# A change to a kernel

A Trainium2 kernel in raw Bass. Each change is traced through the code before it is run; then its result is given, and at the end why.

## The inputs

From the reference program:

~~~python
D_MODEL = 1024
BATCH = 1
SEQ = 512
DEPTH = 1
CHUNK = 64
MIX_WIDTH = D_MODEL
CONV_W = MIX_WIDTH // 2
LRU_W = MIX_WIDTH - CONV_W
N_CONV_HEADS = 8
N_LRU_HEADS = 8
CONV_HD = CONV_W // N_CONV_HEADS
LRU_HD = LRU_W // N_LRU_HEADS
SHORT_CONV_K = 3
LRU_CONV_K = 4
LRU_C = 8.0
N_IN = 3 * CONV_W + 2 * LRU_W
PEER_HEADS = 8
PEER_TOPK = 16
N_KEYS = 128
N_EXPERTS = N_KEYS * N_KEYS
PEER_DK = 128
PEER_DK_HALF = PEER_DK // 2
PEER_BLOCK = 128
EPS = 1e-6
MIX_WIDTH_2 = D_MODEL
MOBA_WIDTH = MIX_WIDTH_2 // 2
MOBA_HEAD_DIM = 64
MOBA_HEADS = MOBA_WIDTH // MOBA_HEAD_DIM
MOBA_BLOCK = 256
MOBA_TOPK = 3
QUERY_CHUNK = 128
GDN_WIDTH = MIX_WIDTH_2 - MOBA_WIDTH
GDN_HEAD_DIM = 128
GDN_HEADS = GDN_WIDTH // GDN_HEAD_DIM
GDN_CONV = 4
GDN_CHUNK = 64
IN_SPLITS = (MOBA_WIDTH,) * 4 + (GDN_WIDTH,) * 4 + (GDN_HEADS, GDN_HEADS)
IN_WIDTH = sum(IN_SPLITS)
RMS_EPS = 1e-6
NEG_INF = -1e30
_drawn_inputs = setup_inputs
def setup_inputs(seed=0):
    out = dict(first_inputs(seed))
    for name, value in second_inputs(seed + 1).items():
        if name != "x":
            out[name + "_2"] = value
    return out
def setup_inputs(seed=0):
    import zlib
    import numpy as np
    out = dict(_drawn_inputs(seed))
    spreads = {}
    factors = {'norm1_g': 3.989, 'b_r': 8.0, 'b_i': 8.0, 'gn_a': 7.615, 'gn_b': 7.588, 'norm2_g': 5.241}
    for name, (base, spread) in spreads.items():
        noise = np.random.default_rng([zlib.crc32(name.encode()), seed]).standard_normal(out[name].shape)
        drawn = base * np.exp(spread * noise) if base else spread * noise
        out[name] = __import__('jax').numpy.asarray(drawn.astype(out[name].dtype))
    for name, factor in factors.items():
        out[name] = (out[name] * factor).astype(out[name].dtype)
    return out
~~~

## The kernel

This version passes the check below. Parts that the changes do not touch are left out, as marked.

~~~python
from contextlib import ExitStack
import concourse.bass as bass
from concourse import mybir
P = 128
D = 1024
KC = D // P
T = 512
TB = T // P
F32 = mybir.dt.float32
F32R = mybir.dt.float32r
U32 = mybir.dt.uint32
ALU = mybir.AluOpType
ACT = mybir.ActivationFunctionType
AX_X = mybir.AxisListType.X
EPS = 1e-6
HEADS = 8
TOPK = 16
N_KEYS = 128
LOWEST = -3.0e38
RAW = 4
SPLIT = 2
U_IN = 0
U_OUT = U_IN + 20
U_Q = U_OUT + 8
U_EU = U_Q + 8
U_EV = U_EU + N_KEYS
U_IN2 = U_EV + N_KEYS
U_OUT2 = U_IN2 + 32
U_END = U_OUT2 + 8
QUAD = 4
WT = 32
GROUP = 4
ONEHOT = 16
TOK_PER_UNIT = 8
COLS = {}
_n = 0
for _name, _k in (("n1", 8), ("n2", 8), ("fin", 8), ("pre2", 8), ("post2", 8), ("gn", 8),
                  ("cbb", 4), ("br", 4), ("bi", 4), ("lam", 4), ("gdn", 1),
                  ("caw", 12), ("cbw", 16), ("c2w", 48), ("bada", 48), ("c", 8), ("alog", 4), ("dtb", 4)):
    COLS[_name] = _n
    _n += _k
N_COLS = _n
GH = 4
LEVELS = 7
MH = 8
def second_block_steps():
    steps = []
    slots = iter(range(MH * TB + 4))
    def attend():
        i = next(slots, None)
        if i is None:
            return
        if i >= 4:
            steps.append(("pv", i - 4))
        if 3 <= i < MH * TB + 3:
            steps.append(("turn", i - 3))
        if i < MH * TB:
            steps.append(("logits", i))
        if 1 <= i <= MH * TB:
            steps.append(("probs", i - 1))
    for w in range(28):
        if 1 <= w <= 12:
            steps.append(("tanh", w - 1))
        if 12 <= w < 20:
            steps.append(("square", w - 12))
        steps.append(("unit", w))
        if w <= 12:
            steps.append(("conv", w))
        if 12 <= w < 20:
            steps.append(("sum", w - 12))
        if w == 13:
            steps.append(("rates", 0))
        if w == 14:
            steps.append(("rates_turned", 0))
        if w == 16:
            steps.append(("cumulate", 0))
        if 13 <= w <= 20:
            steps.append(("scale", w - 13))
        if w >= 20 and w % 2 == 0:
            steps.append(("rows", w // 2 - 10))
        if w >= 20 and w % 2 == 1:
            steps.append(("products", w // 2 - 10))
            steps.append(("decay", w // 2 - 10))
    fill = 28
    steps += [("mask", 0, 0), ("mask", 0, 1)]
    for level in range(LEVELS):
        for what, tb in (("M", 0), ("M", 1), ("X", 0), ("M", 2), ("X", 1), ("M", 3), ("X", 2), ("X", 3)):
            if what == "X":
                if fill < 32:
                    steps.append(("unit", fill))
                elif fill == 32:
                    steps += [("values", q) for q in range(TB)]
                    attend()
                else:
                    attend()
                fill += 1
            steps.append((what, level, tb))
            if what == "M" and 4 * level + tb + 2 < 4 * LEVELS:
                steps.append(("mask", level + (tb + 2) // 4, (tb + 2) % 4))
    for tb in range(TB):
        steps.append(("tokens", tb))
        attend()
        steps.append(("solve", tb))
    for tb in range(TB):
        steps.append(("read", tb))
        attend()
        steps.append(("scan", tb))
    for h in range(GH):
        steps += [("gsquare", h), ("gsum", h)]
        if h:
            steps.append(("gout", h - 1))
        attend()
    steps.append(("gout", GH - 1))
    for i in slots:
        raise AssertionError("the attention is not over")
    for c in range(KC):
        steps.append(("unit", 32 + c))
        if c:
            steps.append(("msum", c - 1))
    steps.append(("msum", KC - 1))
    return steps
STEPS2 = second_block_steps()
JOBS, READERS = {}, []
def _jobs():
    def job(name, readers=1):
        JOBS[name] = len(READERS)
        READERS.append(readers)
    for st in STEPS2:
        kind, n = st[0], st[1:]
# ... lines 130 to 164 left out
    def __init__(self, eng, sem):
        self.eng, self.sem, self.n, self.at = eng, sem, 0, None
    def post(self, ins):
        ins.then_inc(self.sem, 1)
        self.n += 1
        return self.n
    def wait(self):
        self.eng.wait_ge(self.sem, self.n if self.at is None else self.at + self.n)
    def link(self, ins):
        self.post(ins)
        self.wait()
def build(nc, A, out):
    with ExitStack() as ctx:
        def sb(name, shape, dt=F32):
            return ctx.enter_context(nc.sbuf_tensor(name, shape, dt))
        def sem(name):
            return ctx.enter_context(nc.semaphore(name))
        PS = ctx.enter_context(nc.psum_tensor("PS", [P, 8, 512], F32))
# ... lines 183 to 195 left out
        ARENA = 31136
        arena = sb("arena", [P, ARENA])
# ... lines 198 to 212 left out
        def col(name, c=0, n=1):
            return cols[:, COLS[name] + c:COLS[name] + c + n]
# ... lines 215 to 246 left out
        S = region("S", 0, TB * HEADS * 2, N_KEYS)
# ... lines 248 to 268 left out
        craw = region("craw", 14336, 2, 512)
        cv = region("cv", 0, 12, T)
        th2 = region("th2", 6144, 2, T)
        AT = region("AT", 6144, TB, 512)
        IT = region("IT", 8192, TB, 512)
# ... lines 274 to 276 left out
        AO = region("AO", 15360, 2, 512)
        KBd = region("KBd", 16384, 1, 512)[:, 0, :]
        KB = raw[:, 0, :].rearrange("p (a b) -> p a b", a=2)
        VB = raw[:, 1, :].rearrange("p (a b) -> p a b", a=2)
# ... lines 281 to 285 left out
        ND = region("ND", 29080, 1, 512)[:, 0, :]
# ... lines 287 to 291 left out
        L = region("L", 22528, 3, 512)
        PT = [region("PT0", 24064, 1, 512)[:, 0, :], region("PT1", 30616, 1, 512)[:, 0, :]]
# ... lines 294 to 300 left out
        def cols2(at, n):
            return small2[:, at:at + n]
# ... lines 303 to 313 left out
        def h4(ap):
            return ap.rearrange("p (h n) -> p h n", h=GH)
        def dram(name, shape):
            return nc.dram_tensor(name, shape, F32).ap()
# ... lines 318 to 395 left out
        conv_done = sem("conv_done")
        th_ready = sem("th_ready")
        cv_ready = sem("cv_ready")
        norm_ready = sem("norm_ready")
        ba_sb = sem("ba_sb")
        ba_row = sem("ba_row")
# ... lines 402 to 432 left out
        def bank(*name):
            return 2 + JOBS[name] % 4
        def wait_full(eng, *name):
            n = JOBS[name]
            eng.wait_ge(bank_full[n % 4], n // 4 + 1)
        def wait_free(eng, *name):
            n = JOBS[name]
            if n >= 4:
                eng.wait_ge(bank_free[n % 4], sum(READERS[n % 4:n:4]))
        def unit_bank(n):
            return n % 4 if n < 12 else n % 2
        def made(n):
            return n + 1 if n < 8 else n - 7 if n < 24 else n - 15
        def freed_by(name):
            n = JOBS[name]
            return sum(READERS[n % 4:n + 1:4])
        def full(ins, *name):
            ins.then_inc(bank_full[JOBS[name] % 4], 1)
        def freed(ins, *name):
            ins.then_inc(bank_free[JOBS[name] % 4], 1)
        block = ctx.enter_context(nc.Block())
        NQ = N_KEYS // QUAD
        ADA_AFTER = {3: 4, 5: 5, U_OUT + 1: 6, U_OUT + 2: 7, U_OUT + 3: 8, U_OUT + 4: 9, U_Q + 2: 10, U_Q + 4: 11}
        Y_ORDER = (0, 1, 4, 5, 6, 2, 7, 3)
        Y_SQUARE = (11, 14, 15, 16, 17, 18, 19, 20)
        Y_SUM = (12, 15, 16, 17, 18, 19, 20, 20)
        Y_SCALE = (13, 16, 17, 18, 19, 20, 20, 20)
        X_ORDER = (6, 7, 0, 1, 2, 3, 4, 5)
        GATES = 5
        N1 = 48
        N2 = N1 + T // TOK_PER_UNIT
        def z_of(u):
            if u < 4:
                return "xr", u
            if u < 8:
                return "gr", u - 4
            return ("xa", "gc", "gb")[(u - 8) % 3], (u - 8) // 3
        @block.sync
        def _(sp_):
            def unit(u, src):
                if u >= RAW:
                    sp_.wait_ge(lo_split, u - RAW + 1)
                sp_.dma_start(raw[:, u % RAW, :], src).then_inc(raw_in[u % RAW], 16)
            def ada_half(h):
                for i in (2 * h, 2 * h + 1):
                    if i >= 4:
                        sp_.wait_ge(ada_used, i - 3)
                    sp_.dma_start(ada_w[:, i % 4, :], A["w_ada"][h][:, 2048 * (i % 2):2048 * (i % 2) + 2048]
                                  ).then_inc(ada_in[i % 4], 16)
# ... lines 482 to 497 left out
            for u in range(RAW, 20):
                unit(u, A["w_in"][u])
                if u in (12, 14):
                    ada_half(u // 2)
            for u in range(U_OUT, U_Q):
                unit(u, A["w_out"][u - U_OUT])
                if u - U_OUT in (4, 5):
                    ada_half(4 + u - U_OUT)
            for u in range(U_Q, U_EU):
                unit(u, A["w_q"][u - U_Q])
                if u - U_Q in (2, 3):
                    ada_half(8 + u - U_Q)
            sp_.wait_ge(pool_made, 3)
            for c in range(2):
                sp_.dma_start(keys[64 * c:64 * c + 64, :, P * c:P * c + P], A["keys"][c]).then_inc(keys_in, 16)
            def quad(i, b):
                sp_.dma_start(gate_q[:, b, :], gates_d[i].rearrange("a p c n -> (a p) (c n)") if not isinstance(i, int)
                              else gates_d[i].rearrange("p c n -> p (c n)")).then_inc(gq_in[b], 16)
                sp_.dma_start(gel_q[:, b, :], gel_d[i].rearrange("a p c n -> (a p) (c n)") if not isinstance(i, int)
                              else gel_d[i].rearrange("p c n -> p (c n)")).then_inc(eq_in[b], 16)
            def expert_u(first, r):
                for k in range(RAW):
                    sp_.wait_ge(lo_split, r * RAW + (U_EU + first + k - RAW + 1))
                    sp_.dma_start(raw[:, k, :], A["expert_u"][bass.ds(r * RAW + (first + k), 1)].rearrange(
                        "a p n -> (a p) n")).then_inc(raw_in[k], 16)
# ... lines 523 to 546 left out
            for w in range(32):
                unit(U_IN2 + w, A["w_in2"][w])
            for w in range(8):
                if w == 2:
                    sp_.wait_ge(pv_done, MH * TB)
                    sp_.wait_ge(wu_ready, TB)
                unit(U_OUT2 + w, A["w_out2"][w])
            for c in range(KC):
                sp_.wait_ge(out_ready, c + 1)
                sp_.dma_start(out[c * P:(c + 1) * P, :], xres[:, c, :]).then_inc(done_out, 16)
            sp_.wait_ge(done_out, 16 * KC)
        @block.gpsimd
        def _(pool):
            chain = Chain(pool, pool_chain)
            chain.post(pool.memset(small[:, 0:8], EPS))
            chain.post(pool.memset(ones[:, :], 1.0))
            chain.post(pool.memset(ident[:, :], 0.0))
            chain.post(pool.memset(upper[:, :], 1.0))
            chain.post(pool.memset(halves[:, :], 1.0))
            chain.post(pool.memset(bd_r[:, :, :], 0.0))
            chain.post(pool.memset(bd_i[:, :, :], 0.0))
            for m in range(4):
                chain.post(pool.memset(xrp[:, m, 0:4], 0.0))
            for b in range(2):
                chain.post(pool.memset(pc[:, b, 0:4], 0.0))
            chain.post(pool.iota(iota_i[:, :], [[1, P]], base=0, channel_multiplier=0))
            chain.wait()
            chain.post(pool.tensor_copy(iota[:, :], iota_i[:, :]))
            chain.post(pool.affine_select(out=ident[:, :], in_=ident[:, :], compare_op=ALU.not_equal, fill=1.0,
                                          base=0, pattern=[[-1, P]], channel_multiplier=1))
            chain.post(pool.affine_select(out=upper[:, :], in_=upper[:, :], compare_op=ALU.is_ge, fill=0.0,
                                          base=0, pattern=[[1, P]], channel_multiplier=-1))
            chain.post(pool.affine_select(out=halves[:, 0:64], in_=halves[:, 0:64], compare_op=ALU.is_ge, fill=0.0,
                                          base=63, pattern=[[0, 64]], channel_multiplier=-1))
            chain.post(pool.affine_select(out=halves[:, 64:128], in_=halves[:, 64:128], compare_op=ALU.is_ge, fill=0.0,
                                          base=-64, pattern=[[0, 64]], channel_multiplier=1))
            chain.wait()
            pool.nop().then_inc(pool_made, 2)
            def lower(u, k, r=None):
                at = (lambda v: v) if r is None else (lambda v: r + v)
                pool.wait_ge(hi_split, at(u + 1))
                pool.tensor_tensor(w_lo[:, k % SPLIT, :], raw[:, k % RAW, :], w_hi[:, k % SPLIT, :].bitcast(F32),
                                   ALU.subtract).then_inc(lo_split, 1)
            for u in range(U_Q):
                lower(u, u)
            pool.wait_ge(y_ready, 8)
            pool.wait_ge(ahi_ready, 17)
            pool.memset(keys[:, :, :], 0.0).then_inc(pool_made, 1)
            for u in range(U_Q, U_EU):
                lower(u, u)
            chain.link(pool.iota(iota_i[:, :], [[1, P]], base=0, channel_multiplier=-1))
            for n in range(4):
                chain.post(pool.tensor_copy(ND[:, n * P:(n + 1) * P], iota_i[:, :]))
            chain.wait()
            for n in range(3):
                chain.post(pool.tensor_scalar(ND[:, n * P:(n + 1) * P], ND[:, n * P:(n + 1) * P],
                                              float(P * (n - 3)), 0.0, ALU.add, ALU.add))
            chain.post(pool.affine_select(out=ND[:, 384:512], in_=ND[:, 384:512], compare_op=ALU.is_ge, fill=-1.0e32,
                                          base=0, pattern=[[-1, P]], channel_multiplier=1))
            chain.link(pool.memset(masks[:, :, :], 0.0))
            for n in range(LEVELS):
                b = 1 << n
                odd = masks[:, n, :].rearrange("p (m e r) -> p m e r", e=2, r=b)[:, :, 1, :]
                chain.link(pool.memset(odd, 1.0))
                chain.link(pool.affine_select(out=odd, in_=odd, compare_op=ALU.is_ge, fill=0.0, base=0,
                                              pattern=[[-2 * b, P // (2 * b)], [0, b]], channel_multiplier=1))
                chain.link(pool.affine_select(out=odd, in_=odd, compare_op=ALU.is_ge, fill=0.0, base=b - 1,
                                              pattern=[[2 * b, P // (2 * b)], [0, b]], channel_multiplier=-1))
            pool.nop().then_inc(pool_made, 1)
            with pool.Fori(0, (U_IN2 - U_EU) // RAW) as r:
                for k in range(RAW):
                    lower(U_EU + k, k, r * RAW)
            for u in range(U_IN2, U_IN2 + SPLIT):
                lower(u, u)
            for st in STEPS2:
                kind, n, tb = st[0], st[1], st[-1]
                if kind == "unit" and U_IN2 + n + SPLIT < U_END:
                    lower(U_IN2 + n + SPLIT, n + SPLIT)
                    if 2 <= n < 10:
                        if n == 2:
                            pool.wait_ge(rinv_ready, 11)
                            pool.wait_ge(alo_ready, 32)
                            pool.wait_ge(sq_ready, 32)
                        pool.tensor_tensor(xres[:, n - 2, :], xres[:, n - 2, :], rinv, ALU.mult).then_inc(x1_ready, 1)
                if kind == "mask":
                    if n == 0 and tb == 0:
                        pool.wait_ge(at_ready, TB)
                        pool.wait_ge(pool_made, 4)
                    if n or tb >= 2:
                        wait_full(pool, "m", *((n, tb - 2) if tb >= 2 else (n - 1, tb + 2)))
                    pool.tensor_tensor(h4(AO[:, tb % 2, :]), h4(AT[:, tb, :]),
                                       masks[:, n, :].unsqueeze(1).to_broadcast([P, GH, P]), ALU.mult).then_inc(ao_ready, 1)
        @block.tensor
        def _(pe):
            def linear(u, k, bank, r=None, split=None, order=range(KC), between=None):
                pe.wait_ge(lo_split, u + 1 if r is None else r + (u + 1))
                for i, c in enumerate(order):
                    if split is not None:
                        pe.wait_ge(alo_ready, split + i + 1)
                    for n, (w, x) in enumerate(((w_hi, act_hi), (w_lo, act_hi), (w_hi, act_lo))):
                        mm = pe.matmul(PS[:, bank, :], w[:, k % SPLIT, c * P:(c + 1) * P], x[:, c, :],
                                       start=(i == 0 and n == 0), stop=(i == KC - 1 and n == 2))
                    if between:
                        between(i, c)
                mm.then_inc(unit_done, 1)
            def squares(first, count, index, mat):
                for c in range(count):
                    square_sum(first, c, count, index, mat)
            def square_sum(first, c, count, index, mat):
                if index >= 2 and c == 0:
                    pe.wait_ge(rms_ready, index - 1)
                pe.wait_ge(sq_ready, first + c + 1)
                mm = pe.matmul(PS[:, 6 + index % 2, :], mat[:, :], sq[:, (first + c) % 2, :],
                               start=(c == 0), stop=(c == count - 1))
                mm.then_inc(sq_used, 1)
                if c == count - 1:
                    pe.wait_ge(sq_used, first + count)
                    pe.nop().then_inc(sum_ready, 1)
            def ada_half(h):
                pe.wait_ge(ada_acc, h + 1)
                for n in range(4):
                    mm = pe.matmul(PS[:, 5, 4 * h + n:4 * h + n + 1], acc[:, h % 2, n * P:(n + 1) * P], ones[:, 0:1],
                                   start=True, stop=True)
                mm.then_inc(ada_done, 1)
# ... lines 671 to 717 left out
            for c in range(8):
                if c < 3:
                    pe.wait_ge(x_ready, 8)
                else:
                    pe.wait_ge(q_sb, c - 2)
                linear(U_Q + c, U_Q + c, (U_Q + c) % 3, split=16 if c == 0 else None)
                if U_Q + c in ADA_AFTER:
                    ada_half(ADA_AFTER[U_Q + c])
            pe.wait_ge(q_sb, 8)
            pe.wait_ge(keys_in, 32)
# ... lines 728 to 736 left out
            for k in range(2):
                linear(U_EU + k, k, k)
            with pe.Fori(0, (N1 - 2) // 2) as r:
                for k in range(2):
                    pe.wait_ge(gelu_done, r * 2 + (k + 1))
                    linear(U_EU + 2 + k, k, k, r * 2)
            for tb in range(TB):
                pe.wait_ge(routed_ready, tb + 1)
# ... lines 745 to 749 left out
            def gate_group(g, k, r=None, first=False):
                at = (lambda v: v) if r is None else (lambda v: r + v)
                if not first:
                    pe.wait_ge(gate_sb, at(g - 3))
                pe.wait_ge(hot_ready, at(g + 1))
                for t in range(GROUP):
                    s = (GROUP * k + t) % ONEHOT
                    mm = pe.matmul(PS[:, 2 + k % 4, t * P:(t + 1) * P], hot_i[:, s, :], hot_j[:, s, :],
                                   start=True, stop=True)
                mm.then_inc(gate_ps, 1)
            def both(k, r_u, r_g, first=False):
                at = N1 + k
                pe.wait_ge(gelu_done, at - 1 if r_u is None else r_u + (at - 1))
                linear(U_EU + at, k, k % 2, r_u)
                for g in (2 * k, 2 * k + 1):
                    gate_group(g, g, r_g, first and g < 4)
# ... lines 766 to 770 left out
            with pe.Fori(0, (N_KEYS - N2) // 2) as r:
                for k in range(2):
                    pe.wait_ge(gelu_done, r * 2 + (N2 + k - 1))
                    linear(U_EU + N2 + k, k, k, r * 2)
            def experts(b, k, r=None, start=False, stop=False):
                at = (lambda v: v) if r is None else (lambda v: r + v)
                pe.wait_ge(lo_split, at(U_EV + b + 1))
                pe.wait_ge(clo_ready, at(b + 1))
                for c in range(KC):
                    for n, (w, x) in enumerate(((w_hi, act_hi), (w_lo, act_hi), (w_hi, act_lo))):
                        mm = pe.matmul(PS[:, c, :], w[:, k % SPLIT, c * P:(c + 1) * P], x[:, k % 2, :],
                                       start=(start and n == 0), stop=(stop and n == 2), skip_group_check=True)
                mm.then_inc(unit_done, 1)
# ... lines 784 to 793 left out
            def heads(name, lhs, rhs, at=None):
                b = bank(*name)
                wait_free(pe, *name)
                for h in range(GH):
                    mm = pe.matmul(PS[:, b, h * P:(h + 1) * P], lhs(h), rhs(h), start=True, stop=True)
                full(mm, *name)
            def both_sums(i, c):
                if i == 0:
                    pe.wait_ge(fg_ready, 1)
                pe.wait_ge(sq_ready, 24 + i + 1)
                pe.matmul(PS[:, 6, :], ones[:, :], sq[:, i % 2, :], start=(i == 0), stop=(i == KC - 1))
                mm = pe.matmul(PS[:, 7, :], fin2[:, c, :], sq[:, i % 2, :], start=(i == 0), stop=(i == KC - 1))
                mm.then_inc(sq_used, 1)
                if i == KC - 1:
                    pe.wait_ge(sq_used, 24 + KC)
                    pe.nop().then_inc(sum_ready, 2)
            def turned(name, src, n=4):
                b = bank(*name)
                wait_free(pe, *name)
                for h in range(n):
                    mm = pe.transpose(PS[:, b, h * P:(h + 1) * P], src(h), ident[:, :])
                full(mm, *name)
            for st in STEPS2:
# ... lines 817 to 840 left out
                if kind == "rates_turned":
                    pe.wait_ge(ba_row, 1)
                    wait_free(pe, "bat")
                    for q in range(TB):
                        mm = pe.transpose(PS[:, bank("bat"), 8 * q:8 * q + 8], th2[0:8, 0, q * P:(q + 1) * P], ident[0:8, 0:8])
                    full(mm, "bat")
                if kind == "sum":
# ... lines 848 to 853 left out
                if kind == "products":
# ... lines 855 to 858 left out
                    pe.wait_ge(norm_ready, 8)
                    heads(("kk", tb), lambda h: cv[:, 4 + h, t], lambda h: cv[:, 4 + h, t])
                    heads(("qk", tb), lambda h: cv[:, 4 + h, t], lambda h: cv[:, h, t])
                if kind == "M":
                    pe.wait_ge(ao_ready, 4 * n + tb + 1)
# ... lines 864 to 870 left out
                if kind == "tokens":
                    turned(("kt", tb), lambda h: cv[:, 4 + h, t])
                    pe.wait_ge(cv_ready, 12)
                    turned(("vt", tb), lambda h: cv[:, 8 + h, t])
                if kind == "solve":
                    pe.wait_ge(tok_dve, tb + 1)
# ... lines 877 to 883 left out
                if kind == "scan":
# ... lines 885 to 891 left out
                    for h in range(GH):
                        o = PS[:, bank("o", tb), h * P:(h + 1) * P]
                        if tb:
                            pe.matmul(o, h4(state)[:, h, :], cv[:, h, t], start=True, stop=False)
                        mm = pe.matmul(o, h4(vn)[:, h, :], h4(IT[:, tb, :])[:, h, :], start=(tb == 0), stop=True)
                    full(mm, "o", tb)
                    if tb < TB - 1:
                        pe.wait_ge(tok_act, tb + 1)
                        heads(("su", tb), lambda h: cv[:, 4 + h, t], lambda h: h4(vn)[:, h, :])
                if kind == "values":
                    pe.wait_ge(p_dve, 24)
# ... lines 903 to 946 left out
        def _(act):
            chain = Chain(act, act_chain)
            def upper_part(u, k, r=None):
                at = (lambda v: v) if r is None else (lambda v: r + v)
                if r is None:
                    act.wait_ge(raw_in[k % RAW], 16 * (u // RAW + 1))
                else:
                    act.wait_ge(raw_in[k % RAW], r * (16 // RAW) + 16 * (u // RAW + 1))
                if r is not None or u >= SPLIT:
                    act.wait_ge(unit_done, at(u - SPLIT + 1))
                act.activation(w_hi[:, k % SPLIT, :], raw[:, k % RAW, :], ACT.Copy).then_inc(hi_split, 1)
            def square(n, src, scale=1.0, buf=None):
                if n >= 2:
                    act.wait_ge(sq_used, n - 1)
                act.activation((sq if buf is None else buf)[:, n % 2, :], src, ACT.Square, scale=scale).then_inc(sq_ready, 1)
            def root(index, width, count=None):
                act.wait_ge(sum_ready, count or index + 1)
                if index >= 2:
                    act.wait_ge(rinv_ready, index - 1)
                act.activation(rms[:, index % 2, :], PS[:, 6 + index % 2, :], ACT.Sqrt, bias=eps,
                               scale=1.0 / width).then_inc(rms_ready, 1)
            def operand(n, shift=None, chunk=None):
                act.wait_ge(tmp_ready, made(n))
                if shift is None:
                    act.activation(act_hi[:, n % 8 if chunk is None else chunk, :], tmp[:, n % 2, :], ACT.Copy).then_inc(ahi_ready, 1)
                else:
                    act.activation(act_hi[:, n % 8 if chunk is None else chunk, :], tmp[:, n % 2, :], ACT.Identity, bias=shift).then_inc(ahi_ready, 1)
# ... lines 974 to 1023 left out
            def y_upper(i):
                act.wait_ge(y_scaled, i + 1)
                act.activation(act_hi[:, Y_ORDER[i], :], y[:, Y_ORDER[i], :], ACT.Copy).then_inc(ahi_ready, 1)
# ... lines 1027 to 1043 left out
            for c in range(8):
                act.wait_ge(unit_done, U_Q + c + 1)
                upper_part(U_Q + c + SPLIT, U_Q + c + SPLIT)
                act.activation(qT[:, c, :], PS[:, (U_Q + c) % 3, :], ACT.Copy).then_inc(q_sb, 1)
            for n in range(TB * 4):
                act.wait_ge(score_ps, n + 1)
                act.activation(S[:, 4 * n:4 * n + 4, :].rearrange("p a b -> p (a b)"), PS[:, 3 + n % 2, :],
                               ACT.Copy).then_inc(score_sb, 1)
            def expert_act(u, k, r=None, first=False):
                at = (lambda v: v) if r is None else (lambda v: r + v)
                act.wait_ge(unit_done, at(U_EU + u + 1))
                upper_part(U_EU + u + SPLIT, k + SPLIT, r)
                b = (k // 2) % 2
                if not first and k % 2 == 0:
                    if r is None:
                        act.wait_ge(gel_st[b], 16 * (u // 4))
                    else:
                        act.wait_ge(gel_st[b], r * 4 + 16 * (u // 4))
                act.activation(gel[:, b, 512 * (k % 2):512 * (k % 2) + 512], PS[:, k % 2, :], ACT.Gelu).then_inc(gelu_done, 1)
            def store_gel(u, k, quad_index, r=None):
                b = (k // 2) % 2
                act.wait_ge(gelu_done, u + 1 if r is None else r + (u + 1))
                dst = gel_d[quad_index]
                dst = dst.rearrange("p c n -> p (c n)") if isinstance(quad_index, int) else \
                    dst.rearrange("a p c n -> (a p) (c n)")
                act.dma_start(dst[:, 1024 * b:1024 * b + 1024], gel[:, b, :]).then_inc(gel_st[b], 16)
# ... lines 1070 to 1084 left out
            def gate_copy(g, k, b, r=None):
                at = (lambda v: v) if r is None else (lambda v: r + v)
                act.wait_ge(gate_ps, at(g + 1))
                t0 = (GROUP * k) % WT
                act.activation(stage_w[:, b, :].rearrange("p (j t) -> p j t", t=WT)[:, :, t0:t0 + GROUP],
                               PS[:, 2 + k % 4, :].rearrange("p (t j) -> p j t", t=GROUP), ACT.Copy).then_inc(gate_sb, 1)
# ... lines 1091 to 1137 left out
            def copy(dst, name, sem_=None, scale=1.0):
                wait_full(act, *name)
                act.activation(dst, PS[:, bank(*name), :], ACT.Copy, scale=scale).then_inc(sem_, 1)
            for st in STEPS2:
                kind, n, tb = st[0], st[1], st[-1]
                t = slice(tb * P, (tb + 1) * P)
                if kind == "unit":
# ... lines 1145 to 1153 left out
                    if n >= 32:
                        act.activation(mx[:, n - 32, :], PS[:, n % 2, :], ACT.Copy).then_inc(mx_ready, 1)
                        act.wait_ge(mx_ready, n - 31)
                        square(44 + n - 32, mx[:, n - 32, :])
                if kind == "tanh":
                    act.wait_ge(conv_done, n + 1)
                    if n >= 2:
                        act.wait_ge(cv_ready, n - 1)
                    act.activation(th2[:, n % 2, :], cv[:, n, :], ACT.Tanh).then_inc(th_ready, 1)
                if kind == "square":
                    act.wait_ge(cv_ready, n + 1)
                    square(32 + n, cv[:, n, :])
                if kind == "sum":
                    root(12 + n, 1)
# ... lines 1168 to 1192 left out
                if kind == "tokens":
                    wait_full(act, "kt", tb)
                    act.wait_ge(tok_dve, tb + 1)
                    for h in range(GH):
                        ins = act.activation(cv[:, 4 + h, t], PS[:, bank("kt", tb), h * P:(h + 1) * P], ACT.Copy,
                                             scale=egcum[:, 32 + 4 * tb + h:33 + 4 * tb + h])
                        ins.then_inc(kd_chain, 1)
# ... lines 1200 to 1209 left out
                if kind == "scan":
                    wait_full(act, "o", tb)
                    act.activation(cv[:, 8:12, t], h4(PS[:, bank("o", tb), :]), ACT.Copy).then_inc(o_ready, 1)
                    act.wait_ge(o_ready, tb + 1)
                    freed(act.nop(), "o", tb)
# ... lines 1215 to 1221 left out
                if kind == "gsquare":
                    act.wait_ge(o_ready, TB)
                    if n == 0:
                        act.wait_ge(wu_ready, TB)
                    square(40 + n, cv[:, 8 + n, :], buf=sqb)
                if kind == "gsum":
                    wait_full(act, "gs", n)
# ... lines 1229 to 1246 left out
                if kind == "gout" and n == GH - 1:
                    act.wait_ge(pv_done, MH * TB)
                    for h in range(GH):
                        act.wait_ge(gn_done, h + 1)
                        act.activation(act_hi[:, 4 + h, :], cv[:, 8 + h, :], ACT.Copy).then_inc(ahi_ready, 1)
            root(24, D, 21)
        @block.vector
        def _(dve):
            chain = Chain(dve, dve_chain)
            v = nc.vector
            def log1p(z, x, t1, t2, acc):
                chain.link(v.tensor_scalar(t1, x, 2.0, None, ALU.add))
                chain.link(v.reciprocal(t2, t1))
                chain.link(v.tensor_tensor(z, x, t2, ALU.mult))
                chain.link(v.tensor_tensor(t1, z, z, ALU.mult))
                chain.link(v.tensor_scalar(acc, t1, 1.0 / 19, 1.0 / 17, ALU.mult, ALU.add))
                for n in range(15, 0, -2):
                    chain.link(v.tensor_tensor(acc, acc, t1, ALU.mult))
                    chain.link(v.tensor_scalar(acc, acc, 1.0 / n, None, ALU.add))
                chain.link(v.tensor_tensor(acc, acc, z, ALU.mult))
                chain.link(v.tensor_scalar(acc, acc, 2.0, None, ALU.mult))
            def invert(index, read=0, by=None):
                dve.wait_ge(rms_ready, index + 1)
                if read:
                    dve.wait_ge(by or tmp_ready, read)
                v.reciprocal(rinv, rms[:, index % 2, :]).then_inc(rinv_ready, 1)
                dve.wait_ge(rinv_ready, index + 1)
            def scaled(n, src, gain):
                v.scalar_tensor_tensor(out=tmp[:, n % 2, :], in0=src, scalar=gain, in1=rinv, op0=ALU.mult,
                                       op1=ALU.mult).then_inc(tmp_ready, 1)
            def rest(n, shift=None, chunk=None):
                dve.wait_ge(tmp_ready, made(n))
                dve.wait_ge(ahi_ready, n + 1)
                k = n % 8 if chunk is None else chunk
                v.scalar_tensor_tensor(out=act_lo[:, k, :], in0=tmp[:, n % 2, :],
                                       scalar=0.0 if shift is None else shift,
                                       in1=act_hi[:, k, :].bitcast(F32), op0=ALU.add,
                                       op1=ALU.subtract).then_inc(alo_ready, 1)
            def normed(n0, index, gains, shift, last=(0, None)):
                if index is not None:
                    invert(index, *last)
                for c in range(9):
                    if c < 8:
                        if c >= 2:
                            dve.wait_ge(alo_ready, n0 + c - 1)
                        scaled(n0 + c, xres[:, c, :], gains[:, c:c + 1])
                    if c:
                        rest(n0 + c - 1, None if shift is None else shift[:, c - 1:c])
# ... lines 1295 to 1353 left out
            def recur_1(g):
                dve.wait_ge(s_ready, g + 1)
                if g:
                    dve.wait_ge(s_used, g)
                    chain.wait()
                chain.link(v.tensor_scalar(lru_q, tr[:, g, :], -1.0, 1.0, ALU.mult, ALU.add))
                chain.link(v.reciprocal(lru_q, lru_q))
                chain.link(v.scalar_tensor_tensor(out=ti[:, g, :], in0=ti[:, g, :], scalar=1.0, in1=xc[:, g, :],
                                                  op0=ALU.add, op1=ALU.mult))
                chain.post(v.tensor_tensor(ti[:, g, :], ti[:, g, :], lru_q, ALU.mult))
                v.scalar_tensor_tensor(out=xc[:, g, :], in0=tr[:, g, :], scalar=1.0, in1=lru_q, op0=ALU.add,
                                       op1=ALU.mult).then_inc(s_used, 1)
            def recur_2(g):
                dve.wait_ge(root_ready, g + 1)
                chain.link(v.tensor_tensor(ti[:, g, :], ti[:, g, :], tr[:, g, :], ALU.mult))
                chain.link(v.tensor_tensor_scan(tr[:, g, :], xc[:, g, :], ti[:, g, :], 0.0, ALU.mult, ALU.add))
                v.tensor_tensor(y[:, 4 + g, :], tr[:, g, :], gg[:, g, :], ALU.mult).then_inc(y_ready, 1)
            def scale_y(i):
                c = Y_ORDER[i]
                if i:
                    invert(1 + i, i, y_scaled)
                else:
                    invert(1, 8)
                v.scalar_tensor_tensor(out=y[:, c, :], in0=y[:, c, :], scalar=col("gn", c), in1=rinv, op0=ALU.mult,
                                       op1=ALU.mult).then_inc(y_scaled, 1)
# ... lines 1379 to 1493 left out
            def hot(g, r=None, rt=None, first=False):
                if not first:
                    dve.wait_ge(gate_ps, g - 3 if r is None else r + (g - 3))
                for t in range(GROUP):
                    tok = GROUP * g + t
                    s = tok % ONEHOT
                    at = slice(tok, tok + 1) if r is None else bass.ds(rt + tok, 1)
                    v.tensor_scalar(hot_i[:, s, :], iota[:, :], routeT[:, 0, at], None, ALU.is_equal)
                    ins = v.tensor_scalar(hot_j[:, s, :], iota[:, :], routeT[:, 1, at], routeT[:, 2, at],
                                          ALU.is_equal, ALU.mult)
                ins.then_inc(hot_ready, 1)
# ... lines 1505 to 1542 left out
            dve.wait_ge(fg_ready, 1)
            dve.wait_ge(unit_done, U_IN2)
            for i in range(9):
                if i < 8:
                    c = X_ORDER[i]
                    v.scalar_tensor_tensor(out=xres[:, c, :], in0=PS[:, c, :], scalar=ada[:, 40 + c:41 + c],
                                           in1=xres[:, c, :], op0=ALU.mult, op1=ALU.add).then_inc(x_ready, 1)
                if i:
                    c = X_ORDER[i - 1]
                    dve.wait_ge(x_ready, 8 + i)
                    dve.wait_ge(ahi_ready, 24 + i)
                    v.scalar_tensor_tensor(out=act_lo[:, c, :], in0=xres[:, c, :], scalar=fgain[:, c:c + 1],
                                           in1=act_hi[:, c, :].bitcast(F32), op0=ALU.mult,
                                           op1=ALU.subtract).then_inc(alo_ready, 1)
            v.memset(cin[:, :, 0:4], 0.0).then_inc(pads_ready, 1)
            chain.link(v.tensor_scalar(hc2w, col("c2w", 0, 48), 0.5, None, ALU.mult))
            dve.wait_ge(sum_ready, 12)
            invert(10, 16)
            v.scalar_tensor_tensor(out=tmp[:, 0, :], in0=PS[:, 7, :], scalar=1.0 / D, in1=rinv, op0=ALU.mult,
                                   op1=ALU.mult).then_inc(mean_ready, 1)
            dve.wait_ge(mean_ready, 1)
            v.tensor_tensor(tmp[:, 1, :], tmp[:, 0, :], rinv, ALU.mult).then_inc(mean_ready, 1)
            dve.wait_ge(rms_ready, 12)
            v.reciprocal(rr, rms[:, 1, :]).then_inc(rinv_ready, 1)
            dve.wait_ge(rinv_ready, 12)
            v.tensor_tensor(rr, rr, rinv, ALU.mult).then_inc(rr_ready, 1)
            dve.wait_ge(rr_ready, 1)
            def per_head(dst, name, scalars, at, ops=(ALU.mult,), second=None, last=None):
                wait_full(dve, *name)
                for h in range(GH):
                    chain.post(v.tensor_scalar(h4(dst)[:, h, :], PS[:, bank(*name), h * P:(h + 1) * P],
                                               scalars[:, at + h:at + h + 1], second, *ops))
            def all_heads(ap):
                return ap.unsqueeze(1).to_broadcast([P, GH, P])
            for st in STEPS2:
                kind, n, tb = st[0], st[1], st[-1]
                t = slice(tb * P, (tb + 1) * P)
                if kind == "conv":
                    if n < 12:
                        dve.wait_ge(unit_done, U_IN2 + n + 1)
                        if n >= 2:
                            dve.wait_ge(conv_done, n - 1)
                        else:
                            dve.wait_ge(pads_ready, 1)
                        v.tensor_tensor(cin[:, n % 2, 3:515], PS[:, unit_bank(n), :], rr, ALU.mult).then_inc(p_dve, 1)
                    if n >= 1:
                        dve.wait_ge(th_ready, n)
                        v.scalar_tensor_tensor(out=cv[:, n - 1, :], in0=th2[:, (n - 1) % 2, :], scalar=1.0,
                                               in1=cv[:, n - 1, :], op0=ALU.add, op1=ALU.mult).then_inc(cv_ready, 1)
                    if n < 12:
                        w = [hc2w[:, 12 * k + n:12 * k + n + 1] for k in range(4)]
                        dve.wait_ge(p_dve, n + 1)
                        chain.link(v.tensor_scalar(cv[:, n, :], cin[:, n % 2, 0:512], w[0], None, ALU.mult))
                        for k in range(1, 4):
                            ins = v.scalar_tensor_tensor(out=cv[:, n, :], in0=cin[:, n % 2, k:k + 512], scalar=w[k],
                                                         in1=cv[:, n, :], op0=ALU.mult, op1=ALU.add)
                            if k < 3:
                                chain.link(ins)
                            else:
                                ins.then_inc(conv_done, 1)
                if kind == "unit" and 12 <= n < 32:
                    dve.wait_ge(unit_done, U_IN2 + n + 1)
                    if n < 16:
                        v.scalar_tensor_tensor(out=aq[:, n - 12, :], in0=PS[:, n % 2, :], scalar=0.125, in1=rr,
                                               op0=ALU.mult, op1=ALU.mult).then_inc(p_dve, 1)
                    else:
                        dst = ak[:, n - 16, :] if n < 20 else av[:, n - 20, :] if n < 24 else \
                            az[:, n - 24, :] if n < 28 else dz[n - 28]
                        if n == 31:
                            dve.wait_ge(conv_done, 12)
                        v.tensor_tensor(dst, PS[:, n % 2, :], rr, ALU.mult).then_inc(p_dve, 1)
                if (kind == "unit" and 25 <= n < 32) or (kind == "values" and n == 0):
                    k = n - 25 if kind == "unit" else 7
                    dve.wait_ge(z_th, k + 1)
                    dve.wait_ge(p_dve, 25 + k)
                    dst = az[:, k, :] if k < 4 else dz[k - 4]
                    v.scalar_tensor_tensor(out=dst, in0=tmp[:, k % 2, :], scalar=1.0, in1=dst,
                                           op0=ALU.add, op1=ALU.mult).then_inc(z_done, 1)
                if kind == "rates":
                    wait_full(dve, "ba")
                    v.tensor_tensor(th2[0:8, 0, :], PS[0:8, bank("ba"), :], rr[0:8, :], ALU.mult).then_inc(ba_row, 1)
                    dve.wait_ge(ba_row, 1)
                    freed(dve.nop(), "ba")
                if kind == "rates_turned":
                    wait_full(dve, "bat")
                    b3 = ba.rearrange("p (q n) -> p q n", n=8)
                    freed(v.tensor_copy(ba, PS[:, bank("bat"), 0:32]), "bat")
                    dve.wait_ge(bank_free[JOBS[("bat",)] % 4], 1)
                    dve.nop().then_inc(ba_sb, 1)
                    chain.link(v.tensor_tensor(dx.rearrange("p (q n) -> p q n", n=4), b3[:, :, 4:8],
                                               col("dtb", 0, 4).unsqueeze(1).to_broadcast([P, TB, 4]), ALU.add))
                    chain.link(v.tensor_scalar(dt1, dx, -1.0, None, ALU.mult))
                    v.tensor_tensor(dax, dx, dt1, ALU.max).then_inc(rate_in, 1)
                    dve.wait_ge(rate_in, 1)
                    dve.wait_ge(rate_out, 3)
                    log1p(dz_, dexp, dt1, dt2, dacc)
                    chain.link(v.tensor_scalar(dx, dx, 0.0, None, ALU.max))
                    chain.link(v.tensor_tensor(dacc, dacc, dx, ALU.add))
                    chain.link(v.tensor_tensor(dacc.rearrange("p (q n) -> p q n", n=4), dacc.rearrange("p (q n) -> p q n", n=4),
                                               ealog.unsqueeze(1).to_broadcast([P, TB, 4]), ALU.mult))
                    chain.link(v.tensor_scalar(beta, beta, 0.5, 0.5, ALU.mult, ALU.add))
                    v.tensor_scalar(rate, dacc, -1.0, None, ALU.mult).then_inc(rate_ready, 1)
                    dve.wait_ge(rate_ready, 1)
                if kind == "scale":
                    if n:
                        invert(12 + n, n, norm_ready)
                    else:
                        invert(12, 8, x1_ready)
                    v.scalar_tensor_tensor(out=cv[:, n, :], in0=cv[:, n, :], scalar=float(P) ** -0.5 if n < 4 else 1.0,
                                           in1=rinv, op0=ALU.mult, op1=ALU.mult).then_inc(norm_ready, 1)
                if kind == "cumulate":
                    wait_full(dve, "cum")
                    chain.link(v.tensor_copy(gcum[:, 0:32], PS[:, bank("cum"), 0:32]))
                    freed(dve.nop(), "cum")
                    chain.post(v.tensor_scalar(ngc, gcum[:, 0:16], -1.0, None, ALU.mult))
                    v.tensor_tensor(gcum[:, 32:48], gcum[:, 16:32], gcum[:, 0:16], ALU.subtract).then_inc(cum_in, 1)
                    dve.wait_ge(cum_out, 1)
                    chain.link(v.tensor_tensor(bge, beta, egcum[:, 0:16], ALU.mult))
                if kind == "rows":
                    if tb:
                        wait_full(dve, "br", tb - 1)
                    for h in range(GH):
                        k = 4 * tb + h
                        chain.post(v.tensor_scalar(h4(M1[:, 0, :])[:, h, :], upper[:, :], rate[:, k:k + 1], None, ALU.mult))
                        chain.post(v.tensor_scalar(h4(M1[:, 1, :])[:, h, :], ident[:, :], beta[:, k:k + 1], None, ALU.mult))
                    chain.post(v.tensor_copy(h4(Dm[:, tb, :]), all_heads(ident[:, :])))
# ... lines 1669 to 1672 left out
                if kind == "decay":
# ... lines 1674 to 1687 left out
                    chain.post(v.tensor_tensor(h4(IT[:, tb, :]), h4(IT[:, tb, :]), all_heads(upper[:, :]), ALU.mult))
                    chain.link(v.tensor_tensor(cv[:, 0:4, t], cv[:, 0:4, t], h4(AO[:, 1, :]), ALU.mult))
                    dve.nop().then_inc(at_ready, 1)
                if kind == "X":
# ... lines 1692 to 1735 left out
                if kind == "gout":
# ... lines 1737 to 1743 left out
                    dve.wait_ge(rinv_ready, 20 + n + 1)
                    chain.link(v.scalar_tensor_tensor(out=cv[:, 8 + n, :], in0=cv[:, 8 + n, :], scalar=col("gdn"),
                                                      in1=rinv, op0=ALU.mult, op1=ALU.mult))
                    v.scalar_tensor_tensor(out=cv[:, 8 + n, :], in0=cv[:, 8 + n, :], scalar=0.5, in1=dz[n],
                                           op0=ALU.mult, op1=ALU.mult).then_inc(gn_done, 1)
                if kind == "gout" and n == GH - 1:
                    dve.wait_ge(gn_done, GH)
                    dve.wait_ge(pv_done, MH * TB)
                    for h in range(GH):
                        dve.wait_ge(ahi_ready, 36 + h + 1)
                        v.tensor_tensor(act_lo[:, 4 + h, :], cv[:, 8 + h, :], act_hi[:, 4 + h, :].bitcast(F32),
                                        ALU.subtract).then_inc(alo_ready, 1)
                if kind == "logits":
# ... lines 1757 to 1793 left out
def units(w, order=None):
    import numpy as np
    n = w.shape[1] // P
    u = w.reshape(KC, P, n, P).transpose(2, 1, 0, 3).reshape(n, P, D)
    return np.ascontiguousarray(u if order is None else u[order])
def kernel(**inputs):
# ... lines 1800 to 1828 left out
    for name, v in e.items():
        arrays[f"in_{name}"] = _np.ascontiguousarray(v)
        aps[name] = nc.dram_tensor(f"in_{name}", v.shape, F32, kind="ExternalInput").ap()
    out = nc.dram_tensor("out_0", (D, T), F32, kind="ExternalOutput").ap()
# ... lines 1833 to 1836 left out
~~~

## The check

Each version is built for the chip and then run in the instruction-level simulator with its race detector on. The run must end, and the outputs must be finite and agree with the reference within bounds. A version can fail by a data race, a semaphore race, a deadlock, NaN or inf, wrong values, a read of memory that it has not written, or a refusal by the build. The simulator fills memory that was never written with NaN and refuses most reads of bytes that still belong to an earlier tile.

## Change 1, to the kernel above

~~~diff
--- before.py
+++ after.py
@@ -59,11 +59,11 @@
         if 1 <= i <= MH * TB:
             steps.append(("probs", i - 1))
     for w in range(28):
-        if 1 <= w <= 12:
-            steps.append(("tanh", w - 1))
         if 12 <= w < 20:
             steps.append(("square", w - 12))
         steps.append(("unit", w))
+        if 1 <= w <= 12:
+            steps.append(("tanh", w - 1))
         if w <= 12:
             steps.append(("conv", w))
         if 12 <= w < 20:
@@ -589,10 +589,11 @@
                                    ALU.subtract).then_inc(lo_split, 1)
             for u in range(U_Q):
                 lower(u, u)
+            lower(U_Q, U_Q)
             pool.wait_ge(y_ready, 8)
             pool.wait_ge(ahi_ready, 17)
             pool.memset(keys[:, :, :], 0.0).then_inc(pool_made, 1)
-            for u in range(U_Q, U_EU):
+            for u in range(U_Q + 1, U_EU):
                 lower(u, u)
             chain.link(pool.iota(iota_i[:, :], [[1, P]], base=0, channel_multiplier=-1))
             for n in range(4):
@@ -1585,10 +1586,6 @@
                         else:
                             dve.wait_ge(pads_ready, 1)
                         v.tensor_tensor(cin[:, n % 2, 3:515], PS[:, unit_bank(n), :], rr, ALU.mult).then_inc(p_dve, 1)
-                    if n >= 1:
-                        dve.wait_ge(th_ready, n)
-                        v.scalar_tensor_tensor(out=cv[:, n - 1, :], in0=th2[:, (n - 1) % 2, :], scalar=1.0,
-                                               in1=cv[:, n - 1, :], op0=ALU.add, op1=ALU.mult).then_inc(cv_ready, 1)
                     if n < 12:
                         w = [hc2w[:, 12 * k + n:12 * k + n + 1] for k in range(4)]
                         dve.wait_ge(p_dve, n + 1)
@@ -1600,6 +1597,10 @@
                                 chain.link(ins)
                             else:
                                 ins.then_inc(conv_done, 1)
+                    if n >= 1:
+                        dve.wait_ge(th_ready, n)
+                        v.scalar_tensor_tensor(out=cv[:, n - 1, :], in0=th2[:, (n - 1) % 2, :], scalar=1.0,
+                                               in1=cv[:, n - 1, :], op0=ALU.add, op1=ALU.mult).then_inc(cv_ready, 1)
                 if kind == "unit" and 12 <= n < 32:
                     dve.wait_ge(unit_done, U_IN2 + n + 1)
                     if n < 16:
~~~

### Trace

1. Hunks, in order.
   - `second_block_steps`: for w = 1..12, `("tanh", w-1)` moves from before `("square", w-12)` and `("unit", w)` to after them. Only the ACT branch is printed for that kind; it touches th2, `conv_done`, `cv_ready`, `th_ready`.
   - Pool: `lower(U_Q, U_Q)`, unit 28, moves ahead of the `y_ready`/`ahi_ready` waits and the keys memset. It touches w_lo[0], raw[0], w_hi[0], `hi_split`, `lo_split`.
   - DVE `conv`: the finishing write of cv[n-1] (reads th2[(n-1)%2], posts `cv_ready`) moves behind the taps of cv[n].

2. Pool: can unit 28 be lowered early? U_Q = 28, slot 28%2 = 0, raw slot 0. `pool.wait_ge(hi_split, at(u + 1))` waits for 29. ACT posts that after `act.wait_ge(unit_done, at(u - SPLIT + 1))`, 27, so units 0..26 are finished and w_lo[0], last used by unit 26, is free. `lo_split` still counts in order and the later range starts at 29, so nothing is lowered twice.

3. Can the early wait hold up the memset in a cycle? The printed reader of `pool_made` 3 is SP, before the keys DMAs and after all its w_q units. Unit 28's upper part needs unit 26, not keys. ACT's printed q loop starts upper parts at 30, so 28 and 29 belong to the omitted lines for the w_out phase. No printed cycle appears. The `lo_split` 29 that SP takes for unit 32 frees only raw[0], whose read has completed. Key consumers still wait for `keys_in` 32. This hunk closes.

4. ACT/DVE deadlock? At w = 1, ACT runs unit 1, then tanh 0, which waits `conv_done` 1; DVE posted it in conv 0. DVE conv 1 writes cin[1], runs the taps, posts `conv_done` 2, then waits `th_ready` 1. At w = 6, tanh 5 waits `conv_done` 6 and `cv_ready` 4, both posted by the end of conv 5. At w = 12, square 0 needs `cv_ready` 1, unit 12 runs, tanh 11 needs `conv_done` 12 and `cv_ready` 10; conv 12 then needs `th_ready` 12. DVE posts `p_dve` before each th wait, so PE's banks can free. No cycle in the printed lines.

5. Data in the loop. cv[n-1] is finished after `th_ready` n, and tanh n-1 itself waited `conv_done` n, so the taps' last write and the tanh read are both ordered. cin[n%2] is rewritten under `dve.wait_ge(conv_done, n - 1)`, covering conv n-2. Tanh n overwrites th2[n%2] under `cv_ready` n-1, covering cv[n-2]. Values are unchanged; these accesses close.

6. Who writes th2 after the loop? At w = 13, `rates` does `v.tensor_tensor(th2[0:8, 0, :], ...)` on DVE. Slot 0 was last read by the finish of cv[10], in conv 11, posting `cv_ready` 11. Is that read ordered before the write?
   Earlier order in conv 11: cin write, finish of cv[10], then three `chain.link` taps. The waits on those later DVE completions stood between the read and the rates write.
   New order in conv 11: taps, `conv_done` 12, `th_ready` 11 wait, finish of cv[10]. After it DVE issues aq 12, waits `th_ready` 12, finishes cv[11], issues aq 13 and reaches rates. No printed wait there names `cv_ready` 11.

7. Does a wait imply it through another engine? `th_ready` 12 comes from tanh 11, which needs `cv_ready` 10 and `conv_done` 12; the latter is now posted before the cv[10] finish. `unit_done` for 13 follows PE's reuse of bank 1, last read by unit 9 (`p_dve` 10). Square 1 needs only `cv_ready` 2. The PE lines before the `ba` job are omitted; freeing banks 2 and 3 needs `p_dve` 12, from cin 11, also before the finish. Only `p_dve` 13 or later would cover it, and no printed need for that exists.

8. Does DVE order alone suffice? The Trainium skill's VectorE page describes a drain, yet says the drain is not a data-visibility fence and measures stale same-engine reads without a semaphore; for write-after-read it gives no such failure. The kernel guards same-engine overwrites throughout: cin by `conv_done`, rinv by `invert(12 + n, n, norm_ready)`, lru_q by `s_used`. Those waits treat the hazard as needing a semaphore, and th2 slot 0 has lost its one.

9. Weighing: no certain hang and no arithmetic change. The remaining exposure is DVE's overwrite of th2[0:8, 0, :] against the cv[10] finish, independent of schedule as far as printed waits go. An omitted PE wait, or acceptance of FIFO order, would close it. The forecast is a data race on th2, with passing as the close alternative.

Verdict before the run: it fails with a data race (chance of passing: 45 in 100).

### Result

The version failed with a data race.

~~~text
RaceCondition: Single-core race (core 0)
WRITE(arena) without proper synchronization with prior op READ(arena) which is DVE instruction #2403, but this WRITE is only synchronized with DVE instructions through #2402.
Prior Instruction I-9499 : DVE TensorScalarPtr wait:S[th_ready]>=11 out=[dt.float32@arena_set+5120:[[31136, 128], [1, 512]]] in=[dt.float32@arena_set+6144:[[31136, 128], [1, 512]], 1, dt.float32@arena_set+5120:[[31136, 128], [1, 512]]] op0=AluOpType.add reverse0=False op1=AluOpType.mult reverse1=False apply_transpose=False is_tensor_scalar_addr=False is_scalar_tensor_tensor=True is_tensor_tensor_scan=False negate_second_output=False  update:S[cv_ready]++1
Current Instruction I-9507 : DVE TensorTensor wait:S[bank_full2]>=1 out=[dt.float32@arena_set+6144:[[31136, 8], [1, 512]]] in=[dt.float32@PS_set+1024:[[4096, 8], [1, 512]], dt.float32@arena_set+29592:[[31136, 8], [1, 512]]] op=AluOpType.mult  update:S[ba_row]++1
~~~

## Trying a fix

Step 6 found this fault. I-9499, waiting for `th_ready` 11, reads arena+6144; I-9507, posting `ba_row`, overwrites it, synchronized only through DVE #2402, not read #2403. A repair needs a `cv_ready` wait before `rates` writes; 12 counts both finishes and keeps the new order.

~~~diff
--- before.py
+++ after.py
@@ -1622,4 +1622,5 @@
                 if kind == "rates":
                     wait_full(dve, "ba")
+                    dve.wait_ge(cv_ready, 12)
                     v.tensor_tensor(th2[0:8, 0, :], PS[0:8, bank("ba"), :], rr[0:8, :], ALU.mult).then_inc(ba_row, 1)
                     dve.wait_ge(ba_row, 1)
~~~

`rates` comes at w = 13, after conv 12 has issued the twelfth `cv_ready` post, so the wait can be met and covers both th2 finishes. No count or space changes. The remaining risk is a later access that leaned on the old tap order; the printed squares, scales and PE tokens reach cv through `cv_ready`. The moved tanh and keys steps already show no printed cycle, so passing is likely. Chance of passing: 88 in 100.

The patched version passed the check.

The run confirms that the wait orders the pair; the patched version was not run on a chip. The patch cures the fault and undoes nothing. Count 12 also covers the cv[11] finish, which reads slot 1, so that finish can no longer overlap the `rates` write; 11 would order the pair. "A repair needs a `cv_ready` wait" is too narrow: `p_dve` 13 would also do. No printed line shows another place to mend.

## Why change 1 failed

The rule that decides comes from the message: an earlier DVE read counts as finished only through a wait or an explicit drain, not through queue order. Before the change the cv[10] finish stood ahead of the cv[11] taps, so their `chain.link` waits covered it, and so did `conv_done` 12 through tanh 11 and `th_ready` 12.

On a chip (not run) harm is unlikely. The Trainium skill's VectorE page measures stale data only for read-after-write, and finds one intervening DVE op enough there. Three stand here: aq[0], the finish of cv[11] and aq[1]. The pair here is a write after a read.

The trace in hindsight. The forecast was right, and step 6 decided it.

Step 7 overstates with "Only `p_dve` 13 or later would cover it": `cv_ready` 11 covers it too. The other counts hold: unit 9 frees bank 1 at `p_dve` 10, and tanh 11 needs `cv_ready` 10.

Steps 3 and 7 rested partly on left-out ACT and PE lines. The result settles the doubts of steps 8 and 9: no omitted wait ordered the pair, and the checker does not accept DVE queue order for it. The patched version keeps the Pool move and the tanh reordering, so neither fails the check there.

To carry over. When an instruction is moved behind others on the same VectorE queue, list which later waits used to cover its reads and writes. Then find every later access that conflicts with them, inside the loop or after it, and check that a wait, on the instruction itself or on a later compute instruction of the same queue, or an explicit drain still covers its completion.
